# A change to a kernel

A Trainium2 kernel in raw Bass. Each change is traced through the code before it is run; then its result is given, and at the end why.

## The inputs

From the reference program:

~~~python
D_MODEL = 1024
BATCH = 1
SEQ = 512
DEPTH = 1
HEAD_DIM = 64
A_HEADS = 4
A_VDIM = 2 * HEAD_DIM
B_HEADS = 8
B_KV_HEADS = 2
B_WINDOW = 128
C_HEADS = 8
C_KV_HEADS = 2
CMP_BLOCK = 32
CMP_STRIDE = 16
CMP_HIDDEN = 256
SEL_BLOCK = 64
N_SELECT = 16
C_WINDOW = 512
MIX_WIDTH = B_HEADS * HEAD_DIM
N_BRANCH = 3
D_FF = 4 * D_MODEL
NUM_BUCKETS = 32
MAX_DISTANCE = 128
TOTAL_HEADS = A_HEADS + B_HEADS + C_HEADS
Q_BLOCK = 128
SEL_Q_BLOCK = 64
NEG_INF = -1e30
FORCE_BONUS = 1e4
EPS = 1e-6
SPLIT_SIZES = (
    A_HEADS * 2 * HEAD_DIM,
    A_HEADS * 2 * HEAD_DIM,
    A_HEADS * A_VDIM,
    B_HEADS * HEAD_DIM,
    B_KV_HEADS * HEAD_DIM,
    B_KV_HEADS * HEAD_DIM,
    C_HEADS * HEAD_DIM,
    6 * C_KV_HEADS * HEAD_DIM,
    C_HEADS * 3,
    N_BRANCH * D_MODEL,
)
IN_COLS = sum(SPLIT_SIZES)
DEPTH_2 = 2
CHUNK = 64
LEFT_CHUNKS = 8
BAND = (LEFT_CHUNKS + 1) * CHUNK
N_HEADS_A = 8
N_HEADS_C = 8
WIDTH_A = N_HEADS_A * HEAD_DIM
WIDTH_C = N_HEADS_C * HEAD_DIM
N_MOD = 9
def setup_inputs(seed=0):
    out = dict(first_inputs(seed))
    for name, value in second_inputs(seed + 1).items():
        if name != "x":
            out[name + "_2"] = value
    return out
def setup_inputs(seed=0):
    import zlib
    import numpy as np
    out = dict(_drawn_inputs(seed))
    spreads = {}
    factors = {'diff_lambda': 8.0,
     'sinks': 8.0,
     'b_ada_2': 3.755,
     'norm_gain_2': 4.495,
     'qk_gain_2': 8.0,
     'rel_bias_2': 8.0,
     'pool_scale_2': 8.0}
    for name, (base, spread) in spreads.items():
        noise = np.random.default_rng([zlib.crc32(name.encode()), seed]).standard_normal(out[name].shape)
        drawn = base * np.exp(spread * noise) if base else spread * noise
        out[name] = __import__('jax').numpy.asarray(drawn.astype(out[name].dtype))
    for name, factor in factors.items():
        out[name] = (out[name] * factor).astype(out[name].dtype)
    return out
~~~

## The kernel

This version passes the check below. Parts that the changes do not touch are left out, as marked.

~~~python
import numpy as np
import concourse.bass as bass
from concourse import mybir
from contextlib import ExitStack
from dataclasses import dataclass
F32 = mybir.dt.float32
F32R = mybir.dt.float32r
ACT = mybir.ActivationFunctionType
ALU = mybir.AluOpType
P = 128
S = 512
D = 1024
KC = D // P
TB = S // P
EPS = 1e-6
HALF = 64
CMP_N = 31
# ... lines 18 to 25 left out
ADA = 2
ADA_FIRST, ADA_ALL = 3 * KC // ADA, 9 * KC // ADA
ADA_PART = 9
MODS = 72
# ... lines 30 to 35 stand in the diff
SM_N = 65 + 2 * 2 * HALF
LY = dict(gain=0, b_ada=24, pool=96, pool_scale=608, qk=612, f_bias=616)
LY_N = 617
CS = dict(ident=0, pair_ones=128, tri=256, window=384, chunk=512, cmask=640, valid=764, inv_count=765)
CS_N = 765 + 64
ROOTS = dict(model=(1 / D, EPS), query=(1.0, HALF * EPS), key=(1 / HALF, EPS),
             differential=(1 / (P * (1 - LAM_INIT) ** 2), EPS / (1 - LAM_INIT) ** 2))
SCORE_BANKS, T_BANKS, SUM_BANK, O_BANK = (0, 1), (2, 3), 4, 5
# ... lines 44 to 54 left out
TOTAL = {}
PIECES = []
RING = []
SETS = []
HELD = {}
READY = {}
# ... lines 61 to 64 left out
ROOTED = [0]
# ... lines 66 to 69 left out
def tick(name, n=1):
    TOTAL[name] = TOTAL.get(name, 0) + n
    return TOTAL[name]
# ... lines 73 to 113 left out
def mm(g, c, end, half=-1):
    if c == 0 and half <= 0:
        at = RING_AT.get(g.ring, 0)
        g.bank = g.ring[at % len(g.ring)]
        RING_AT[g.ring] = at + 1
        g.before = take(g.bank)
        while g.before and g.before[0] == "qk_out" and g.before[1] > ROOTED[0]:
            LATER.pop(0)[1]()
        HELD[g.bank] = None
        g.pieces = g.pieces()
    src = g.src if half < 0 else (g.src, half)
    put("mm", g, c, end, [READY.get((src, i)) for i in range(c, end)], max(half, g.half))
    if end == g.n and half != 0:
        if g.ends_piece:
            g.done = ("w_used", tick("w_used", len(g.pieces)) + g.passed_by)
        else:
            g.done = ("block_done", tick("block_done"))
        if g.src == "h":
            H_USED[0] = TOTAL.get("w_used", 0)
        g.after(g)
def dense(kind, key, after, n=KC, src="h", ring=BARE_RING, width=P):
# ... lines 135 to 157 left out
def weave(chain, kind, jobs):
    beats = attend(chain, kind)
    total, weight = sum(job.n for job in jobs if isinstance(job, Group)), sum(w for _, w in beats)
# ... lines 161 to 189 left out
        q.inverses = tick("qk_inverse", PARTS)
# ... lines 191 to 193 left out
        HELD[SUM_BANK] = ("qk_rooted", q.n)
# ... lines 195 to 200 left out
        ROOTED[0] = q.n
# ... lines 202 to 212 left out
        READY[dest] = q.n
        HELD[g.bank] = ("qk_out", q.n)
# ... lines 215 to 217 left out
    HELD[g.bank] = ("plain_out", g.index)
# ... lines 219 to 222 left out
def plain(key, dest, ring, width=P):
# ... lines 224 to 258 left out
def norm_square(m, c, half=-1):
# ... lines 260 to 263 left out
    HELD[b] = ("n_added", n)
# ... lines 265 to 269 left out
    HELD[m.sq[0]] = ("n_rooted", n)
# ... lines 271 to 273 left out
    m.before[half] = take(m.spread)
# ... lines 275 to 281 left out
    HELD[b] = ("h_lo", n)
# ... lines 283 to 286 left out
        HELD[m.spread] = ("n_scaled", n)
# ... lines 288 to 347 left out
class Bias:
    n: int
    kind: str
    layer: int
    pair: int
    freed: int = 0
# ... lines 354 to 373 stand in the diff
    need: int = 0
# ... lines 375 to 386 stand in the diff
V_AT = dict(att_a="v0", att_b="v_bc", att_c="v_bc", att_a2="v0", att_c2="v1")
# ... lines 388 to 403 stand in the diff
def load_bias(n, freed):
    if n < len(BIASES):
        BIASES[n].freed = freed
        BIASES[n].loaded = tick(f"bias_loaded{n % 2}", 16 * TILES[BIASES[n].kind])
        put("bias", BIASES[n])
def mask_bias(n):
# ... lines 410 to 420 stand in the diff
    duos: list
    masks: list
def chain_of(kinds, layer):
    return Chain([u for kind in kinds for u in duos_of(kind, layer)], [])
def attend(chain, kind):
    duos, masks = chain.duos, chain.masks
    n = len(duos)
    own = [j for j in range(n) if duos[j].kind == kind]
    lo, hi = (own[0] if own[0] else -2), own[-1] + 1
    def scores(j):
        if j + 2 < n:
            u = duos[j + 2]
            kind = u.kind
# ... lines 434 to 449 stand in the diff
            u = duos[j]
            u.t_before = [take(b) for b in (T_BANKS[:1] if u.kind in ("att_a", "att_b") else T_BANKS)]
            while any(at and at[0] == "qk_out" and at[1] > ROOTED[0] for at in u.t_before):
# ... lines 453 to 482 left out
    def exps(j):
        if j + 2 < n:
            put("exp", duos[j + 2])
    def low(j):
        if 0 <= j and duos[j].last and duos[j].kind != "att_a":
            put("blow", duos[j])
    def scale(j):
        if j + 2 < n:
# ... lines 491 to 501 stand in the diff
        elif 0 < j == lo:
            out += [(lambda j=j: (turns(j), scores(j), copy(j)), w), (lambda j=j: (exps(j), turns(j + 1)), w),
                    (lambda j=j: (products(j), copy(j + 1)), w), (lambda j=j: (low(j), scale(j)), w)]
        elif kind in ("att_b", "att_c", "att_c2"):
            out += [(lambda j=j: (scores(j), products(j)), w), (lambda j=j: (exps(j), low(j)), w),
# ... lines 507 to 515 left out
        HELD[g.bank] = ("cmp_copied", 1)
# ... lines 517 to 526 left out
        at = RING_AT[ring]
        RING_AT[ring] = at + 1
        g = Group("cmpo", 1, "", ring, P, None, None, bank=ring[at % len(ring)])
        g.before = take(g.bank)
        for name in ("cmp_out", "cmp_sq", "vc_done", "cmp_sum", "cmp_inv", "cmp_root", "kc_done"):
            tick(name)
        HELD[g.bank] = ("kc_done", 1)
# ... lines 534 to 562 left out
        HELD[g.bank] = READY[("a", slot)] = ("act_lo", n)
# ... lines 564 to 566 left out
        HELD[g.bank] = ("gated", g.index)
# ... lines 568 to 576 left out
        def after(g, d=d):
# ... lines 578 to 603 left out
    norm.first = norm_chunks(norm, 0)
    for at, _ in enumerate(stretches([half_group(d, 1) for d in range(4, KC)])):
# ... lines 606 to 621 left out
        HELD[b] = ("ada_used", m + 1)
# ... lines 623 to 678 left out
        p.before = [take(b) for b in p.banks]
# ... lines 680 to 694 left out
        HELD[SUM_BANKS[p.side]] = p.ops["P3"].low
# ... lines 696 to 698 left out
        first = which == 0
# ... lines 700 to 754 left out
def ffn(l, n, m, nxt):
    at = 0
    stop = ADA_PART * {(0, 0): 4, (0, 1): 6, (1, 0): 8, (1, 1): 0}[l, n]
    for part, chunks in enumerate(FFN_PARTS):
        first = 0
        if part == 0:
# ... lines 761 to 764 left out
            first = 4
# ... lines 766 to 781 left out
def pool_steps(g, ring):
    def shift(step):
        put("pshift", g, step)
    def last():
# ... lines 786 to 788 left out
        at = RING_AT[ring]
# ... lines 790 to 794 left out
        HELD[b] = READY[("br_b", g)] = ("pool_lo", n)
# ... lines 796 to 802 left out
def layer(l, m):
# ... lines 804 to 845 left out
    after = new_norm((1, 0), *FFN_NORM) if l == 0 else None
# ... lines 847 to 855 left out
def plan():
    put("prep")
    tick("first_loaded", 32)
    tick("prep_loaded", 32)
    tick("late_loaded", 48)
# ... lines 861 to 867 stand in the diff
        norm_square(m, c)
    q = [normed(("aq", i), "query", ("small", "gain", 0), ("r0", i)) for i in range(4)]
    k = [normed(("ak", i), "key", ("small", "gain", 1), ("r0", 4 + i)) for i in range(4)]
# ... lines 871 to 885 left out
    weave(chain, "att_a", [ks[0]] + b + ks[1:] + token_groups(("vbc",), V_BC, "v_bc", ring)
          + [lambda: put("gates", TOTAL["plain_out"])])
# ... lines 888 to 907 left out
def with_operands():
    place, free, gone = 0, set(), set()
    def ready():
        nonlocal place
        while place < len(RING) and (place < NH or place - NH in free):
            one = RING[place]
# ... lines 914 to 932 left out
class Engine:
    def __init__(self, eng, sem, chain):
        self.e, self.sem, self.chain, self.n, self.seen = eng, sem, chain, 0, {}
    def wait_ge(self, name, n):
        if n > self.seen.get(name, 0):
            self.e.wait_ge(self.sem[name], n)
            self.seen[name] = n
# ... lines 940 to 942 left out
    def settle(self):
        self.n += 1
        self.e.wait_ge(self.sem[self.chain], self.n)
def build(nc, x_in, weights, ada, first_small, layer_small, biases, lam_in, c_in, consts, out):
    ctx = ExitStack()
    with ctx:
        def sb(name, shape, dt=F32):
            return ctx.enter_context(nc.sbuf_tensor(name, shape, dt))
# ... lines 951 to 960 left out
        cst = sb("cst", [P, CS_N])
# ... lines 962 to 966 left out
        zeros = sb("zeros", [P, KC])
        plain_res = sb("plain_res", [P, 2])
        shift_d = sb("shift_d", [P, 2, 3, KC // 2])
        n_root = sb("n_root", [P, TB])
        n_inv = sb("n_inv", [P, TB])
# ... lines 972 to 981 stand in the diff
        tri_16 = sb("tri_16", [P, P], mybir.dt.bfloat16)
        eps_t = sb("eps_t", [P, len(ROOTS)])
        def at(name, kb, shape, dt=F32):
            assert kb * 1024 + int(np.prod(shape[1:])) * 4 <= ARENA_KB * 1024, name
            return nc.alloc_sbuf_tensor_at(name, shape, dt, offset=first_byte + int(kb * 1024))
        region = {n: at(n, 16 * i, [P, 8, S]) for i, n in enumerate(("r0", "r1", "r2"))}
# ... lines 988 to 995 left out
        values = dict(v0=v0, v1=v1, v_bc=v_bc)
        bias_t = at("bias_t", 82, [P, 2, 2, S])
        pt_sb = at("pt_sb", 90, [P, 2, S])
        sig_t = at("sig_t", 94, [P, 2, S])
        s_sb = at("s_sb", 98, [P, 4, S])
# ... lines 1001 to 1024 left out
        psum = ctx.enter_context(nc.psum_tensor("psum", [P, 8 * S], F32))
# ... lines 1026 to 1028 left out
        def bank(b, n=S):
            return psum[:, b * S:b * S + n]
        def col(t, c, n=1):
            return t[:, c:c + n]
        def columns(half):
            return slice(0, S) if half < 0 else slice(half * S // 2, (half + 1) * S // 2)
        def blocks(half):
            return range(TB) if half < 0 else range(half * TB // 2, (half + 1) * TB // 2)
        def sink_of(u):
            return int(u.kind == "att_b")
# ... lines 1039 to 1059 left out
        ident = cst[:, CS["ident"]:CS["ident"] + P]
# ... lines 1061 to 1077 left out
        def high_of(op):
            return w_hi[:, op.place % NH, 0:QUARTER]
        def low_of(op):
            return w_hi[:, op.place % NH, QUARTER:2 * QUARTER]
# ... lines 1082 to 1087 stand in the diff
        names = SEMS + [f"loaded{i}" for i in range(NR)] + ["act_chain", "dve_chain", "pool_chain", "out_done"]
        sem = {n: ctx.enter_context(nc.semaphore(n)) for n in names}
        block = ctx.enter_context(nc.Block())
        @block.sync
        def _(sp):
# ... lines 1093 to 1105 left out
            for d in range(KC):
                E.wait_ge("x_added", TOTAL["x_added"] - KC + d + 1)
# ... lines 1108 to 1110 left out
        def _(pool):
# ... lines 1112 to 1159 left out
            for step in STEPS:
                what, one = step[0], step[1] if len(step) > 1 else None
# ... lines 1162 to 1168 left out
        def _(pe):
            E = Engine(pe, sem, None)
            mm = nc.tensor.matmul
# ... lines 1172 to 1175 left out
            def products(g, c0, end, needs, half):
                cs = columns(half)
                for c in range(c0, end):
# ... lines 1179 to 1184 left out
                    first, last = c == 0, c == g.n - 1
# ... lines 1186 to 1193 left out
                    else:
                        E.wait_ge("w_lo", PIECES[p].n)
                        hi, lo = operands[g.src]
# ... lines 1197 to 1208 left out
            def product(op):
# ... lines 1210 to 1227 left out
                for k in range(KC // 2):
                    if what in ("P1", "P2", "P3"):
                        c, cs = k + KC // 2 * (what != "P1"), columns(int(what == "P3"))
                        hi, lo = h_hi[:, c, cs], h_lo[:, c, cs]
                    else:
                        E.wait_ge("t_lo", m.sums + k + 1)
                        j = dict(P5=0, P6=1, P7=2, P4=3)[what]
                        hi, lo = t_hi[:, k, j, :], t_lo[:, k, j, :]
# ... lines 1236 to 1254 left out
            def root_sum(q):
                E.wait_ge("qk_squared", q.n)
                E.wait_at(q.sum_before)
                lhs = ones[:] if q.what == "differential" else pair_ones
                mm(bank(SUM_BANK), lhs, sq_t[:, q.n % 2, :], start=True, stop=True).then_inc(sem["qk_summed"], 1)
            def score(u):
# ... lines 1261 to 1279 stand in the diff
                for before in u.t_before:
                    E.wait_at(before)
# ... lines 1282 to 1316 stand in the diff
                E.wait_at(g.before)
                for kv in (0, 1):
                    for half in (0, 1):
                        for hid in (0, 1):
                            c, x0 = SM["w2"] + (2 * kv + hid) * HALF, kv * HALF + half * CMP_N
# ... lines 1322 to 1371 left out
        def _(act):
# ... lines 1373 to 1379 left out
            def norm_high(m, c, half):
# ... lines 1381 to 1387 left out
                fn(h_hi[:, c, columns(half)], norm_tile(m, c, half), ACT.Identity,
                   bias=norm_coefs(m.which)[1][:, c:c + 1]).then_inc(sem["h_hi"], 1)
# ... lines 1390 to 1393 left out
            def operand(op):
                gate, up = SETS[op.pair.made // 8]
# ... lines 1396 to 1416 left out
            def sums_high(m, k):
                E.wait_ge("t_sum", m.sums + k + 1)
                E.wait_ge("product_done", m.products)
                fn(t_hi[:, k, :, :], t_new[:, k % 2, :, :], ACT.Copy, scale=-1.0).then_inc(sem["t_hi"], 1)
            def root_square(q):
                if q.n > 2:
                    E.wait_ge("qk_summed", q.n - 2)
                if q.what == "differential":
                    E.wait_ge("pv", q.src.n)
# ... lines 1426 to 1430 left out
                if q.what == "differential":
                    fn(region["r0"][:, q.dest[1], :], src, ACT.Copy).then_inc(sem["oa_copied"], 1)
            def root(q):
# ... lines 1434 to 1444 left out
                fn(r, r, ACT.Exp, scale=-0.5).then_inc(sem["act_chain"], 1)
# ... lines 1446 to 1448 left out
            def plain(g, dest):
                E.wait_at(g.done)
                if dest[0] == "f":
                    fn(f_t[:, 0, :], psum[0:8, g.bank * S:(g.bank + 1) * S], ACT.Copy).then_inc(sem["plain_out"], 1)
                elif dest[0] in values:
                    fn(values[dest[0]][:, dest[1], :], bank(g.bank, g.width), ACT.Copy).then_inc(sem["plain_out"], 1)
# ... lines 1455 to 1488 stand in the diff
                    step = 2 * P if u.kind == "att_b" else S
                    src = psum[0:rows, T_BANKS[0] * S:T_BANKS[0] * S + 2 * step]\
                        .rearrange("p (a n) -> p a n", a=2)[:, :, 0:w]
                    to = pt_sb[0:rows, :, 0:w]
                fn(to, src, ACT.Copy).then_inc(sem["pt_copied"], 1)
            def bias(b):
                if b.freed:
                    E.wait_ge("row_min", b.freed)
                if b.kind == "att_c2":
                    E.wait_ge("cum_stored", 16 * (b.layer + 1))
                for t in range(TILES[b.kind]):
# ... lines 1500 to 1504 left out
                    act.dma_start(bias_t[:, b.n % 2, t, :], src).then_inc(sem[f"bias_loaded{b.n % 2}"], 16)
            def forget():
# ... lines 1507 to 1510 left out
                fn(f_t[:, 1, :], f_t[:, 1, :], ACT.Exp, scale=-1.0).then_inc(sem["act_chain"], 1)
                E.settle()
                fn(f_t[:, 1, :], f_t[:, 1, :], ACT.Ln, bias=1.0).then_inc(sem["forget_act"], 2)
                forgets[0] += 1
            forgets = [0]
            for step in STEPS:
                what = step[0]
                if what == "prep":
# ... lines 1519 to 1523 left out
                    act.dma_start(cst[:, 0:P], consts[:, 0:P]).then_inc(sem["first_loaded"], 16)
# ... lines 1525 to 1606 left out
                elif what == "gate":
# ... lines 1608 to 1613 left out
                    scale = -1.0 if isinstance(g, Result) and g.negative else 1.0
# ... lines 1615 to 1640 left out
                elif what == "pool":
                    _, g, b, _, n = step
                    scale = lay[:, (n - 1) // 4, LY["pool_scale"] + g:LY["pool_scale"] + g + 1]
# ... lines 1644 to 1647 left out
        def _(dve):
            E = Engine(dve, sem, "dve_chain")
# ... lines 1650 to 1671 left out
                    .then_inc(sem["dve_chain"], 1)
                E.settle()
                v.scalar_tensor_tensor(t[1], n_out[:, c, far], shift[:, c:c + 1], t[0], ALU.add, ALU.subtract)\
                    .then_inc(sem["dve_chain"], 1)
                v.scalar_tensor_tensor(t[2], n_out[:, k, far], apart[:, k:k + 1], n_out[:, c, far], ALU.subtract,
                                       ALU.subtract).then_inc(sem["dve_chain"], 1)
# ... lines 1678 to 1707 left out
            def operand(op):
                gate, up = SETS[op.pair.made // 8]
# ... lines 1710 to 1719 left out
            def inverse(q, part):
                w = S // PARTS
                r, mean = rs_t[:, q.n % 2, :], bank(SUM_BANK)
                if q.logs and part == 0:
                    E.wait_ge("qk_squares", q.squares)
                    v.scalar_tensor_tensor(mean, mean, -0.5, rs_t[:, (q.n + 1) % 2, :], ALU.mult, ALU.mult)\
                        .then_inc(sem["dve_chain"], 1)
                    E.settle()
                elif q.logs:
                    v.scalar_tensor_tensor(r, mean, 1.5, r, ALU.add, ALU.mult).then_inc(sem["qk_rooted"], 1)
                    E.wait_ge("qk_rooted", q.n)
                else:
                    r = rs_t[:, q.n % 2, part * w:(part + 1) * w]
                    E.wait_ge("qk_rooted", q.n)
                    v.reciprocal(r, r).then_inc(sem["qk_inverse"], 1)
            def root_out(q):
                r = rs_t[:, q.n % 2, :]
                E.wait_ge("qk_inverse", q.inverses)
                E.wait_ge("prep_loaded", 32)
                where, chunk = q.dest
                if q.what == "differential":
                    o = bank(SUM_BANK)
                    E.wait_ge("oa_copied", chunk + 1)
                    v.scalar_tensor_tensor(o, region["r0"][:, chunk, :], gain_of(q.gain), r, ALU.mult, ALU.mult)\
                        .then_inc(sem["qk_out"], 1)
                    E.wait_ge("br_hi", q.out)
                    v.tensor_tensor(branch["br_a"][:, 4 + chunk, :], o, branch["br_a"][:, chunk, :].bitcast(F32),
                                    ALU.subtract).then_inc(sem["br_lo"], 1)
                    return
# ... lines 1749 to 1755 stand in the diff
                    E.wait_ge("bias_masked", u.bias.masked)
                if u.n > 2:
# ... lines 1758 to 1803 stand in the diff
                if kv == 0:
                    v.memset(cmp_x[:, :, :, 2 * CMP_N:HALF], 0.0).then_inc(sem["dve_chain"], 1)
                    E.settle()
                for half in (0, 1):
                    for g in (0, 1):
                        v.tensor_copy(cmp_t[half * HALF:(half + 1) * HALF, kv, g, 0:S - 1],
                                      src[g * HALF:(g + 1) * HALF, half:half + S - 1]).then_inc(sem["dve_chain"], 1)
                        E.settle()
                pos = small[:, SM["pos"] + kv * CMP_STRIDE:SM["pos"] + (kv + 1) * CMP_STRIDE]
                for g in (0, 1):
                    for part in (0, 1):
# ... lines 1815 to 1821 left out
                        else:
                            ins.then_inc(sem["dve_chain"], 1)
                            E.settle()
            def cmp_key(g):
                E.wait_ge("cmp_sum", 1)
                v.tensor_scalar(cmp_s[:, 1, :], bank(SUM_BANK, CMP_N), 1.0 / HALF, EPS, ALU.mult, ALU.add)\
                    .then_inc(sem["dve_chain"], 1)
                E.settle()
                v.reciprocal(cmp_s[:, 1, :], cmp_s[:, 1, :]).then_inc(sem["cmp_inv"], 1)
                E.wait_ge("cmp_root", 1)
                v.scalar_tensor_tensor(kc_sb[:], bank(g.bank, CMP_N), col(small, SM["gain"] + 5), cmp_s[:, 0, :],
                                       ALU.mult, ALU.mult).then_inc(sem["kc_done"], 1)
            def merge(g, d, mode):
# ... lines 1835 to 1837 left out
                if mode == "set":
                    v.scalar_tensor_tensor(m, sig, 1.0, y, ALU.add, ALU.mult).then_inc(sem["y_read"], 1)
                    return
                v.scalar_tensor_tensor(y, sig, 1.0, y, ALU.add, ALU.mult).then_inc(sem["dve_chain"], 1)
# ... lines 1842 to 1863 left out
                    .then_inc(sem["dve_chain"], 1)
                E.settle()
                v.tensor_tensor(shift_d[:, l, n, :], mod[:, l, c + KC // 2:c + KC], mod[:, l, c:c + KC // 2], ALU.subtract)\
                    .then_inc(sem["dve_chain"], 1)
# ... lines 1868 to 1870 left out
                    .then_inc(sem["dve_chain"], 1)
                E.settle()
                v.tensor_scalar(res[:, l, n, :], mod[:, l, c + 2 * KC:c + 3 * KC], 0.5, None, ALU.mult)\
                    .then_inc(sem["dve_chain"], 1)
# ... lines 1875 to 1881 left out
                v.tensor_copy(dst[:, 0:sh], src[:, 0:sh]).then_inc(sem["dve_chain"], 1)
                E.settle()
                v.tensor_tensor(dst[:, sh:S], src[:, sh:S], src[:, 0:S - sh], ALU.add).then_inc(sem["dve_chain"], 1)
# ... lines 1885 to 1889 left out
                v.tensor_tensor(src[:, 0:16], src[:, 0:16], cst[:, w:w + 16], ALU.mult).then_inc(sem["dve_chain"], 1)
                E.settle()
                v.tensor_scalar(src[:, 16:S], src[:, 16:S], 1.0 / 2 ** (g + 1), None, ALU.mult)\
                    .then_inc(sem["dve_chain"], 1)
# ... lines 1894 to 1906 left out
                v.tensor_scalar(f[0], f[0], 0.0, None, ALU.min).then_inc(sem["dve_chain"], 1)
                E.settle()
                v.tensor_tensor(f[0], f[1], f[0], ALU.subtract).then_inc(sem["dve_chain"], 1)
                E.settle()
                v.memset(f[1], 1.0).then_inc(sem["dve_chain"], 1)
# ... lines 1912 to 1915 left out
            for step in STEPS:
                what = step[0]
                if what == "signs":
                    E.wait_ge("prep_loaded", 32)
                    sinks = col(small, SM["sinks"], 8)
                    v.tensor_scalar(sinks, sinks, -1.0, None, ALU.mult).then_inc(sem["dve_chain"], 1)
# ... lines 1922 to 1951 left out
                elif what == "lam":
                    E.wait_ge("late_loaded", 48)
                    for n in (0, 1):
                        v.tensor_tensor_reduce(out=lam_junk[:, n, :], in0=lam_w[:, 2 * n, :], in1=lam_w[:, 2 * n + 1, :],
                                               scale=1.0, scalar=0.0, op0=ALU.mult, op1=ALU.add,
                                               accum_out=lam_t[:, n:n + 1]).then_inc(sem["lam_sums"], 1)
                    v.tensor_copy(ident_16[:], ident).then_inc(sem["dve_chain"], 1)
# ... lines 1959 to 1963 left out
                        .then_inc(sem["dve_chain"], 1)
                    E.settle()
                    v.tensor_scalar(neg_lam[:], neg_lam[:], -LAM_INIT, None, ALU.add).then_inc(sem["dve_chain"], 1)
# ... lines 1967 to 1973 left out
                    v.tensor_scalar(gates[:], gates[:], 0.5, 0.5, ALU.mult, ALU.add).then_inc(sem["dve_chain"], 1)
# ... lines 1975 to 2060 left out
    blocks = {}
# ... lines 2062 to 2071 left out
            blocks["cmp", kv, m] = tiles_of(cmp_w1[0, kv][4 * P * m:4 * P * (m + 1)])
# ... lines 2073 to 2139 left out
    ins = dict(
        x_in=x[0].T.reshape(KC, P, S).transpose(1, 0, 2), weights=weights, ada=ada, first_small=small, layer_small=np.stack(lay),
        biases=np.concatenate([b1, b2]),
        lam_in=np.broadcast_to(diff_lambda[0], (P, 4, HALF)), c_in=np.broadcast_to(c_2, (P, D)), consts=consts)
    ins = {k: arr(v) for k, v in ins.items()}
# ... lines 2145 to 2152 left out
~~~

## The check

Each version is built for the chip and then run in the instruction-level simulator with its race detector on. The run must end, and the outputs must be finite and agree with the reference within bounds. A version can fail by a data race, a semaphore race, a deadlock, NaN or inf, wrong values, a read of memory that it has not written, or a refusal by the build. The simulator fills memory that was never written with NaN and refuses most reads of bytes that still belong to an earlier tile.

## Change 1, to the kernel above

~~~diff
--- before.py
+++ after.py
@@ -30,6 +30,7 @@
 FFN_PARTS = (8, 8, 6)
 TILES = dict(att_a=1, att_b=2, att_c=2, att_a2=2, att_c2=2)
 PARTS = 2
+PARTS_MOST = 3
 ARENA_KB = 106
 TWO = (0, 1)
 SM = dict(mix=0, mlp=8, gain=16, subln=24, sinks=25, pos=33, w2=65)
@@ -354,20 +355,33 @@
     loaded: int = 0
     masked: int = 0
 @dataclass(eq=False)
+class Part:
+    i: int
+    br: str
+    lo: int
+    blocks: int
+    column: int = 0
+    turned: int = 0
+    start: bool = False
+    stop: bool = False
+    @property
+    def width(self):
+        return CMP_N if self.br == "cmp" else self.blocks * P
+    @property
+    def chunks(self):
+        return max(1, self.blocks)
+@dataclass(eq=False)
 class Duo:
     kind: str
     layer: int
     pair: int
-    i: int
-    br: str
-    lo: int
-    blocks: int
-    start: bool
-    stop: bool
+    parts: list
     first: bool
     last: bool
     bias: Bias
     n: int = 0
+    rows: int = 0
+    mapped: int = 0
     s_before: tuple = None
     t_before: tuple = None
     o_before: tuple = None
@@ -375,12 +389,25 @@
     need_v: int = 0
     inv_before: tuple = None
     out: int = 0
+    def __post_init__(self):
+        column = turned = 0
+        for p in self.parts:
+            p.column, p.turned = column, turned
+            column += p.width
+            turned += p.chunks
     @property
     def width(self):
-        return CMP_N if self.br == "cmp" else self.blocks * P
+        return sum(p.width for p in self.parts)
+    @property
+    def chunks(self):
+        return sum(p.chunks for p in self.parts)
     @property
     def at(self):
         return 2 * (self.n % 2)
+    def row(self, p, half):
+        return 2 * PARTS_MOST * (self.n % 2) + 2 * p + half
+    def turn(self, p, half):
+        return self.rows - 2 * len(self.parts) + 2 * p + half + 1
 STAGES = [("att_a", 0), ("att_b", 0), ("att_c", 0), ("att_a2", 0), ("att_c2", 0), ("att_a2", 1), ("att_c2", 1)]
 BIASES = [Bias(4 * n + p, k, l, p) for n, (k, l) in enumerate(STAGES) for p in range(4)]
 Q_AT = dict(att_a="r0", att_b="r1", att_c="r2", att_a2="r0", att_c2="r2")
@@ -388,16 +415,28 @@
 OUT_AT = dict(att_b="br_b", att_c="br_c", att_a2="br_a", att_c2="br_c")
 MASKS = dict(att_a=((3 * P, "tri"),), att_b=((2 * P, "window"), (3 * P, "tri")), att_c=((3 * P, "tri"),),
              att_a2=((3 * P, "chunk"),), att_c2=())
+BLOCKS = dict(att_a=((0, 2), (3,), (1,)), att_b=((0,), (3,), (1,), (2,)), att_a2=((0, 2), (3,), (1,)),
+              att_c2=((0, 2), (3,), (1,)))
+COMPRESSED = dict(win=(0, 1), sel=(2, 3))
+def parts_of(kind):
+    if kind == "att_c":
+        duos = [[Part(i, br, 0, i + 1) for i in own] for own in ((0, 2), (3,), (1,)) for br in ("win", "sel")]
+        for duo in duos[-2:]:
+            duo += [Part(i, "cmp", 0, 0) for i in COMPRESSED[duo[0].br]]
+        return duos
+    los = [max(0, i - 1) if kind == "att_b" else 0 for i in range(TB)]
+    return [[Part(i, "one", los[i], i + 1 - los[i]) for i in own] for own in BLOCKS[kind]]
 def duos_of(kind, layer):
     out = []
     for pair in range(4):
         bias = BIASES[4 * STAGES.index((kind, layer)) + pair]
-        duos = []
-        for i in ((0, 3, 1, 2), (2, 1, 3, 0))[pair % 2]:
-            lo = max(0, i - 1) if kind == "att_b" else 0
-            brs = [("win", i + 1), ("sel", i + 1), ("cmp", 0)] if kind == "att_c" else [("one", i + 1 - lo)]
-            for m, (br, blocks) in enumerate(brs):
-                duos.append(Duo(kind, layer, pair, i, br, lo, blocks, m == 0, m == len(brs) - 1, False, False, bias))
+        parts = parts_of(kind)
+        if pair % 2 and kind != "att_c":
+            parts.reverse()
+        duos = [Duo(kind, layer, pair, own, False, False, bias) for own in parts]
+        for i in range(TB):
+            same = [p for own in parts for p in own if p.i == i]
+            same[0].start = same[-1].stop = True
         duos[0].first = duos[-1].last = True
         out += duos
     return out
@@ -410,11 +449,11 @@
     if n < len(BIASES) and MASKS[BIASES[n].kind]:
         BIASES[n].masked = tick("bias_masked")
         put("mask", BIASES[n])
-def keys_of(u):
+def keys_of(u, p):
     if u.kind == "att_b":
         return ("k5", 0)
     if u.kind == "att_c":
-        return ("k5", 1 if u.br == "sel" else 2)
+        return ("k5", 1 if p.br == "sel" else 2)
     return (Q_AT[u.kind], 4 + u.pair)
 @dataclass(eq=False)
 class Chain:
@@ -434,16 +473,19 @@
             u.n = tick("scores")
             for name in ("probs", "transposed", "pt_copied", "pv"):
                 assert tick(name) == u.n
-            for name in ("row_min", "exps", "inverses"):
-                assert tick(name, 2) == 2 * u.n
+            u.rows = tick("row_min", 2 * len(u.parts))
+            for name in ("exps", "inverses"):
+                assert tick(name, 2 * len(u.parts)) == u.rows
+            if kind == "att_a":
+                u.mapped = tick("first_map", len(u.parts))
             u.s_before = [take(b) for b in SCORE_BANKS]
-            HELD[SCORE_BANKS[0]] = HELD[SCORE_BANKS[1]] = ("probs", u.n) if kind == "att_a" else ("row_min", 2 * u.n)
-            u.need = max(READY[(Q_AT[kind], u.pair)], READY[keys_of(u)])
-            while u.need > ROOTED[0] or u.br == "cmp" and "kc_done" not in TOTAL:
+            HELD[SCORE_BANKS[0]] = HELD[SCORE_BANKS[1]] = ("probs", u.n) if kind == "att_a" else ("row_min", u.rows)
+            u.need = max([READY[(Q_AT[kind], u.pair)]] + [READY[keys_of(u, p)] for p in u.parts])
+            while u.need > ROOTED[0] or any(p.br == "cmp" for p in u.parts) and "kc_done" not in TOTAL:
                 LATER.pop(0)[1]()
             put("score", u)
             if u.last:
-                load_bias(u.bias.n + 2, 2 * u.n)
+                load_bias(u.bias.n + 2, u.rows)
                 masks.append([2, u.bias.n + 2])
     def turns(j):
         if 0 <= j < n:
@@ -491,11 +533,11 @@
             u = duos[j + 2]
             if u.kind == "att_c":
                 u.inv_before = take(SUM_BANK)
-                HELD[SUM_BANK] = ("inverses", 2 * u.n)
+                HELD[SUM_BANK] = ("inverses", u.rows)
             put("prob", u)
     out = []
     for j in range(lo, hi):
-        w = 1 + max([d.blocks for d in duos[max(0, j):j + 3]])
+        w = 1 + max([d.chunks for d in duos[max(0, j):j + 3]])
         if kind == "att_a":
             out += [(lambda j=j: (turns(j), scores(j), copy(j)), w), (lambda j=j: exps(j), w),
                     (lambda j=j: products(j), w), (lambda j=j: (low(j), scale(j)), w)]
@@ -861,7 +903,6 @@
     tick("constants")
     tick("lam_sums", 2)
     tick("lam_exps")
-    tick("first_map", 16)
     m = new_norm(("mix",), *MIX_NORM, WHOLE)
     for c in range(KC):
         READY[("x", c)] = (f"x_loaded{c}", tick(f"x_loaded{c}", 16))
@@ -972,10 +1013,10 @@
         gates = sb("gates", [P, TB, GATES])
         kc_sb = sb("kc_sb", [P, CMP_N])
         vc_sb = sb("vc_sb", [CMP_N, P])
-        row_min = sb("row_min", [P, 4])
-        row_sum = sb("row_sum", [P, 4])
-        row_inv = sb("row_inv", [P, 4])
-        row_scale = sb("row_scale", [P, 4])
+        row_min = sb("row_min", [P, 4 * PARTS_MOST])
+        row_sum = sb("row_sum", [P, 4 * PARTS_MOST])
+        row_inv = sb("row_inv", [P, 4 * PARTS_MOST])
+        row_scale = sb("row_scale", [P, 4 * PARTS_MOST])
         neg_lam = sb("neg_lam", [P, 1])
         lam_t = sb("lam_t", [P, 4])
         ident_16 = sb("ident_16", [P, P], mybir.dt.bfloat16)
@@ -1082,6 +1123,9 @@
         def freed(place):
             one = RING[place - NH]
             return ("w_used", PIECES[one].used + 1) if isinstance(one, int) else ("product_done", one.done)
+        def scores_at(u, p, half):
+            o = SCORE_BANKS[half] * S + p.column
+            return psum[:, o:o + p.width]
         def half_bank(pair, which, right):
             o = pair.banks[which] * S + right * S // 2
             return psum[:, o:o + S // 2]
@@ -1261,19 +1305,23 @@
                 E.wait_ge("qk_out", u.need)
                 for before in u.s_before:
                     E.wait_at(before)
-                if u.br == "cmp":
+                if any(p.br == "cmp" for p in u.parts):
                     E.wait_ge("kc_done", 1)
-                where, chunk = keys_of(u)
-                w, tail = u.width, u.width - P
-                for half in TWO:
-                    rows = slice(half * HALF, (half + 1) * HALF)
-                    q = region[Q_AT[u.kind]][rows, u.pair, u.i * P:(u.i + 1) * P]
-                    k = kc_sb[rows, :] if u.br == "cmp" else region[where][rows, chunk, u.lo * P:u.lo * P + w]
-                    ins = mm(bank(SCORE_BANKS[half], w), q, k, start=True, stop=u.kind != "att_c2")
+                for p in u.parts:
+                    where, chunk = keys_of(u, p)
+                    for half in TWO:
+                        rows = slice(half * HALF, (half + 1) * HALF)
+                        q = region[Q_AT[u.kind]][rows, u.pair, p.i * P:(p.i + 1) * P]
+                        if p.br == "cmp":
+                            k = kc_sb[rows, :]
+                        else:
+                            k = region[where][rows, chunk, p.lo * P:p.lo * P + p.width]
+                        ins = mm(scores_at(u, p, half), q, k, start=True, stop=u.kind != "att_c2", skip_group_check=True)
                 if u.kind == "att_c2":
-                    for half in TWO:
-                        b = SCORE_BANKS[half] * S + tail
-                        ins = mm(psum[:, b:b + P], ident_16[:], tri_16[:], start=False, stop=True)
+                    for p in u.parts:
+                        for half in TWO:
+                            ins = mm(scores_at(u, p, half)[:, p.width - P:p.width], ident_16[:], tri_16[:], start=False,
+                                     stop=True, skip_group_check=True)
                 ins.then_inc(sem["scores"], 1)
             def turn(u):
                 E.wait_ge("probs", u.n)
@@ -1282,35 +1330,36 @@
                 for half in TWO[:1] if u.kind == "att_a" else TWO:
                     s = s_sb[:, u.at + half, sink_of(u):]
                     o = T_BANKS[0] * S + half * 2 * P if u.kind in ("att_a", "att_b") else T_BANKS[half] * S
-                    if u.br == "cmp":
-                        ins = nc.tensor.transpose(psum[0:CMP_N, o:o + P], s[:, 0:CMP_N], ident)
-                    for b in range(u.blocks):
-                        ins = nc.tensor.transpose(psum[:, o + b * P:o + (b + 1) * P], s[:, b * P:(b + 1) * P], ident)
+                    for p in u.parts:
+                        for b in range(p.chunks):
+                            rows, c, t = CMP_N if p.br == "cmp" else P, p.column + b * P, o + (p.turned + b) * P
+                            ins = nc.tensor.transpose(psum[0:rows, t:t + P], s[:, c:c + rows], ident)
                 ins.then_inc(sem["transposed"], 1)
             def pv(u):
                 E.wait_at(u.o_before)
                 E.wait_ge("plain_out", u.need_v)
                 E.wait_ge("pt_copied", u.n)
-                v, o = values[V_AT[u.kind]], O_BANK * S + u.i * P
-                if u.br == "cmp":
+                if any(p.br == "cmp" for p in u.parts):
                     E.wait_ge("vc_done", 1)
-                    for half in TWO:
-                        rows = slice(half * HALF, (half + 1) * HALF)
-                        ins = mm(psum[rows, o:o + P], vc_sb[:, rows], pt_sb[0:CMP_N, half, 0:P], start=u.start,
-                                 stop=u.stop)
-                    ins.then_inc(sem["pv"], 1)
-                    return
-                c = {"att_b": 0, "att_c": P if u.br == "sel" else 2 * P}.get(u.kind, u.pair * P)
-                for b in range(u.blocks):
-                    first, last = u.start and b == 0, u.stop and b == u.blocks - 1
-                    if u.kind == "att_a":
-                        ins = mm(psum[:, o:o + P], v[:, u.lo + b, c:c + P], pt_sb[:, 0, b * P:(b + 1) * P], start=first,
-                                 stop=last)
-                        continue
-                    for half in TWO:
-                        rows = slice(half * HALF, (half + 1) * HALF)
-                        ins = mm(psum[rows, o:o + P], v[:, u.lo + b, c + half * HALF:c + (half + 1) * HALF],
-                                 pt_sb[:, half, b * P:(b + 1) * P], start=first, stop=last)
+                v = values[V_AT[u.kind]]
+                for p in u.parts:
+                    o = O_BANK * S + p.i * P
+                    c = {"att_b": 0, "att_c": P if p.br == "sel" else 2 * P}.get(u.kind, u.pair * P)
+                    for b in range(p.chunks):
+                        first, last = p.start and b == 0, p.stop and b == p.chunks - 1
+                        at_b = slice((p.turned + b) * P, (p.turned + b + 1) * P)
+                        if u.kind == "att_a":
+                            ins = mm(psum[:, o:o + P], v[:, p.lo + b, c:c + P], pt_sb[:, 0, at_b], start=first, stop=last,
+                                     skip_group_check=True)
+                            continue
+                        for half in TWO:
+                            rows = slice(half * HALF, (half + 1) * HALF)
+                            if p.br == "cmp":
+                                values_b, probs = vc_sb[:, rows], pt_sb[0:CMP_N, half, at_b]
+                            else:
+                                values_b = v[:, p.lo + b, c + half * HALF:c + (half + 1) * HALF]
+                                probs = pt_sb[:, half, at_b]
+                            ins = mm(psum[rows, o:o + P], values_b, probs, start=first, stop=last, skip_group_check=True)
                 ins.then_inc(sem["pv"], 1)
             def cmp_out(g):
                 E.wait_ge("cmp_copied", 1)
@@ -1455,34 +1504,34 @@
                 else:
                     fn(region[dest[0]][:, dest[1], :], bank(g.bank), ACT.Copy).then_inc(sem["plain_out"], 1)
             def exps(u):
-                w = u.width + sink_of(u)
-                for half in TWO:
-                    E.wait_ge("row_min", 2 * u.n - 1 + half)
-                    s, r = s_sb[:, u.at + half, 0:w], u.at + half
-                    to = bank(SCORE_BANKS[1], w) if u.kind == "att_a" and half else s
-                    ins = fn(to, s, ACT.Exp, scale=-1.0, bias=row_min[:, r:r + 1], accum_out=row_sum[:, r:r + 1])
-                    ins.then_inc(sem["exps"], 1)
+                for n, p in enumerate(u.parts):
+                    for half in TWO:
+                        E.wait_ge("row_min", u.turn(n, half))
+                        s, r = s_sb[:, u.at + half, p.column:p.column + p.width + sink_of(u)], u.row(n, half)
+                        to = scores_at(u, p, half) if u.kind == "att_a" and half else s
+                        fn(to, s, ACT.Exp, scale=-1.0, bias=row_min[:, r:r + 1], accum_out=row_sum[:, r:r + 1])\
+                            .then_inc(sem["exps"], 1)
             def prob(u):
-                r, o = u.at, sink_of(u)
+                o = sink_of(u)
                 factor = row_scale if u.kind == "att_c" else row_inv
-                E.wait_ge("inverses", 2 * u.n - 1)
-                if u.kind == "att_a":
-                    s = s_sb[:, r, 0:u.width]
-                    fn(s, s, ACT.Copy, scale=factor[:, r:r + 1])
-                    E.wait_ge("inverses", 2 * u.n)
-                    fn(row_scale[:, r + 1:r + 2], row_inv[:, r + 1:r + 2], ACT.Copy, scale=neg_lam[:])\
-                        .then_inc(sem["first_map"], 1)
-                    return
-                for half in TWO:
-                    E.wait_ge("inverses", 2 * u.n - 1 + half)
-                    s = s_sb[:, r + half, o:o + u.width]
-                    ins = fn(s, s, ACT.Copy, scale=factor[:, r + half:r + half + 1])
-                ins.then_inc(sem["probs"], 1)
+                for n, p in enumerate(u.parts):
+                    for half in TWO:
+                        E.wait_ge("inverses", u.turn(n, half))
+                        r = u.row(n, half)
+                        if u.kind == "att_a" and half:
+                            fn(row_scale[:, r:r + 1], row_inv[:, r:r + 1], ACT.Copy, scale=neg_lam[:])\
+                                .then_inc(sem["first_map"], 1)
+                            continue
+                        s = s_sb[:, u.at + half, o + p.column:o + p.column + p.width]
+                        ins = fn(s, s, ACT.Copy, scale=factor[:, r:r + 1])
+                if u.kind != "att_a":
+                    ins.then_inc(sem["probs"], 1)
             def copy(u):
                 E.wait_ge("transposed", u.n)
                 if u.n > 1:
                     E.wait_ge("pv", u.n - 1)
-                rows, w = (CMP_N, P) if u.br == "cmp" else (P, u.width)
+                w = u.chunks * P
+                rows = CMP_N if all(p.br == "cmp" for p in u.parts) else P
                 if u.kind == "att_a":
                     src, to = psum[:, T_BANKS[0] * S:T_BANKS[0] * S + w], pt_sb[:, 0, 0:w]
                 else:
@@ -1749,7 +1798,7 @@
                 v.scalar_tensor_tensor(region[where][:, chunk, :], bank(q.src.bank), gain_of(q.gain), r,
                                        ALU.mult, ALU.mult).then_inc(sem["qk_out"], 1)
             def minima(u):
-                w, r, o = u.width, u.at, sink_of(u)
+                o = sink_of(u)
                 if u.kind == "att_c2":
                     E.wait_ge(f"bias_loaded{u.bias.n % 2}", u.bias.loaded)
                 else:
@@ -1758,46 +1807,49 @@
                     E.wait_ge("transposed", u.n - 2)
                 if o:
                     sinks = small[:, SM["sinks"] + 2 * u.pair:SM["sinks"] + 2 * u.pair + 2]
-                    v.tensor_copy(s_sb[:, r:r + 2, 0:1], sinks.unsqueeze(2)).then_inc(sem["dve_chain"], 1)
+                    v.tensor_copy(s_sb[:, u.at:u.at + 2, 0:1], sinks.unsqueeze(2)).then_inc(sem["dve_chain"], 1)
                     E.settle()
                 E.wait_ge("scores", u.n)
-                for half in TWO:
-                    s = s_sb[:, r + half, o:]
-                    if u.br == "cmp":
-                        c = CS["cmask"] + u.i * CMP_N
-                        tile = cst[:, c:c + CMP_N]
-                    else:
-                        c = 0 if u.kind == "att_c2" else (TB - 1 - u.i + u.lo) * P
-                        tile = bias_t[:, u.bias.n % 2, half if TILES[u.kind] == 2 else 0, c:c + w]
-                    ins = v.tensor_tensor_reduce(out=s[:, 0:w], in0=bank(SCORE_BANKS[half], w), in1=tile, scale=-1.0,
-                                                 scalar=sinks[:, half:half + 1] if o else 3e38, op0=ALU.add,
-                                                 op1=ALU.min, accum_out=row_min[:, r + half:r + half + 1])
-                    ins.then_inc(sem["row_min"], 1)
+                for n, p in enumerate(u.parts):
+                    for half in TWO:
+                        r = u.row(n, half)
+                        if p.br == "cmp":
+                            c = CS["cmask"] + p.i * CMP_N
+                            tile = cst[:, c:c + CMP_N]
+                        else:
+                            c = 0 if u.kind == "att_c2" else (TB - 1 - p.i + p.lo) * P
+                            tile = bias_t[:, u.bias.n % 2, half if TILES[u.kind] == 2 else 0, c:c + p.width]
+                        v.tensor_tensor_reduce(out=s_sb[:, u.at + half, o + p.column:o + p.column + p.width],
+                                               in0=scores_at(u, p, half), in1=tile, scale=-1.0,
+                                               scalar=sinks[:, half:half + 1] if o else 3e38, op0=ALU.add,
+                                               op1=ALU.min, accum_out=row_min[:, r:r + 1]).then_inc(sem["row_min"], 1)
             def inverses(u):
-                r = u.at
                 if u.kind == "att_c":
                     E.wait_at(u.inv_before)
-                for half in TWO:
-                    E.wait_ge("exps", 2 * u.n - 1 + half)
-                    total, at = row_sum[:, r + half:r + half + 1], r + half
-                    if u.kind != "att_c":
-                        v.reciprocal(row_inv[:, at:at + 1], total).then_inc(sem["inverses"], 1)
-                        continue
-                    inv = bank(SUM_BANK)[:, at:at + 1]
-                    v.reciprocal(inv, total).then_inc(sem["dve_chain"], 1)
-                    E.settle()
-                    c = 6 * u.pair + {"cmp": 0, "sel": 1, "win": 2}[u.br] + 3 * half
-                    gate, factor = gates[:, u.i, c:c + 1], row_scale[:, at:at + 1]
-                    if u.br == "cmp" and u.i == 0:
-                        v.scalar_tensor_tensor(factor, inv, col(cst, CS["valid"]), gate, ALU.mult, ALU.mult)\
-                            .then_inc(sem["inverses"], 1)
-                        continue
-                    v.tensor_tensor(factor, inv, gate, ALU.mult).then_inc(sem["inverses"], 1)
+                for n, p in enumerate(u.parts):
+                    for half in TWO:
+                        E.wait_ge("exps", u.turn(n, half))
+                        at = u.row(n, half)
+                        total = row_sum[:, at:at + 1]
+                        if u.kind != "att_c":
+                            v.reciprocal(row_inv[:, at:at + 1], total).then_inc(sem["inverses"], 1)
+                            continue
+                        inv = bank(SUM_BANK)[:, at:at + 1]
+                        v.reciprocal(inv, total).then_inc(sem["dve_chain"], 1)
+                        E.settle()
+                        c = 6 * u.pair + {"cmp": 0, "sel": 1, "win": 2}[p.br] + 3 * half
+                        gate, factor = gates[:, p.i, c:c + 1], row_scale[:, at:at + 1]
+                        if p.br == "cmp" and p.i == 0:
+                            v.scalar_tensor_tensor(factor, inv, col(cst, CS["valid"]), gate, ALU.mult, ALU.mult)\
+                                .then_inc(sem["inverses"], 1)
+                            continue
+                        v.tensor_tensor(factor, inv, gate, ALU.mult).then_inc(sem["inverses"], 1)
                 if u.kind == "att_a":
-                    E.wait_ge("first_map", u.n)
-                    s, w = s_sb[:, r, 0:u.width], u.width
-                    v.scalar_tensor_tensor(s, bank(SCORE_BANKS[1], w), row_scale[:, r + 1:r + 2], s, ALU.mult,
-                                           ALU.add).then_inc(sem["probs"], 1)
+                    for n, p in enumerate(u.parts):
+                        E.wait_ge("first_map", u.mapped - len(u.parts) + n + 1)
+                        s, r = s_sb[:, u.at, p.column:p.column + p.width], u.row(n, 1)
+                        ins = v.scalar_tensor_tensor(s, scores_at(u, p, 1), row_scale[:, r:r + 1], s, ALU.mult, ALU.add)
+                    ins.then_inc(sem["probs"], 1)
             def cmp_gather(kv):
                 E.wait_ge("plain_out", READY["k5", 3 + kv])
                 src = region["k5"][:, 3 + kv, :]
~~~

### Trace

1. Hunks in order.
 - `PARTS_MOST = 3`: new constant.
 - `Part` is new. `Duo` loses `i/br/lo/blocks/start/stop` and gains `parts`, `rows`, `mapped`, `chunks`, `row`, `turn`.
 - `BLOCKS`, `COMPRESSED`, `parts_of`, `duos_of`: one duo may hold several query blocks, and `start`/`stop` are set per query block.
 - `keys_of(u, p)`: key source per part.
 - `attend`: ticks of `row_min`, `exps`, `inverses`, `first_map`; HELD of banks 0, 1, 4; `load_bias`; beat weight.
 - `plan`: `tick("first_map", 16)` removed.
 - `row_min`, `row_sum`, `row_inv`, `row_scale`: 4 to 12 columns.
 - `scores_at`: a column slice of score bank 0 or 1.
 - PE `score`, `turn`, `pv`: loops over parts, banks 0 to 3 and 5, `skip_group_check=True`.
 - ACT `exps`, `prob`; DVE `minima`, `inverses`: loops over parts; ACT `copy`: still one copy per duo, its width from `u.chunks`.

2. Shapes.
 - att_a, att_a2 and att_c2 give (0,2) = 128 + 384 = 512 columns, (3) = 512, (1) = 256. Each fits a 512-column bank and an `s_sb` row of S.
 - att_b holds single parts of at most 256 columns plus one sink column, 257 in all.
 - att_c gives (0,2) win, (0,2) sel, (3) win, (3) sel, then (1) win + cmp 0, 1 and (1) sel + cmp 2, 3. The last two are 256 + 31 + 31 = 318 columns and 2 + 1 + 1 = 4 chunks, so 512 transposed columns.
 - The largest row index is `6*1 + 2*2 + 1` = 11, inside 12. The four small buffers grow by 32 bytes each.

3. Counts. For the first att_a duo, parts 0 and 2 make `u.rows` = 4, and `turn(0,0)` = 4 - 4 + 0 + 0 + 1 = 1, `turn(1,1)` = 4. The second duo (3) has rows 6, with turns 5 and 6. `minima`, `exps`, `inverses` and `prob` each step once per part and half, so the counts match. `first_map` ticks 2 + 1 + 1 = 4 per pair, 16 over four pairs, which equals the removed constant. `u.mapped - len(u.parts) + n + 1` gives 1 and 2 in the first duo.

4. Could att_a deadlock between ACT and DVE? DVE does all reciprocals of the duo before `E.wait_ge("first_map", ...)`. ACT `prob` waits only for those reciprocals and for nothing DVE issues later. No cycle. `probs` rises once per duo, on the last `ins` in both branches.

5. Slot reuse. `minima` waits `transposed` at `u.n - 2` before it rewrites `s_sb[:, u.at + half]`. That transpose waited for `probs`, which follows the old reads of `row_min` and `row_sum` in the same slot. Closed by `E.wait_ge("transposed", u.n - 2)`.

6. Transposes and the mixed copy. For duo 5 of an att_c pair, cmp parts write only rows 0 to 30 at t-columns 256 and 384, while `rows` becomes 128 since not every part is cmp. Rows 31 to 127 are therefore copied stale. Have they been written? The same pair's duo (0,2) transposed 4 full chunks, 512 columns, into both T banks. They are written and finite, and `pv` reads only `pt_sb[0:CMP_N, half, at_b]`. Closed.

7. Do ACT and DVE now meet in a score bank? In att_a duo (0,2), DVE issues minima p0h0, p0h1, p1h0, p1h1 without a wait on ACT. ACT waits `row_min` 2 and then runs exp p0h1 into `scores_at(u, p, 1)`, bank 1 columns 0 to 127. DVE's p1h1 reads bank 1 columns 128 to 511. The bytes are disjoint, but nothing orders the two. Before the change the exp write followed the only DVE read of that bank. The Trainium skill's PSUM page says two engines in one bank and quadrant at once raise a collision even at disjoint columns. By rough timing, ACT's 128-element write tends to fall while DVE works 384 elements in bank 0, so an actual meeting is possible rather than certain. This stands as a possible bank-conflict finding.

8. Score accumulation for att_c2. Every part first issues `mm(scores_at(u, p, half), q, k, start=True, stop=u.kind != "att_c2", ...)`; then a second loop adds `ident_16 x tri_16` with `start=False`. Duo (0,2), bank 0:
 - part 0, start, columns 0 to 127: bits there set;
 - part 2, start, columns 128 to 511: the zero region is the whole 2 KiB bank in the written quadrants, so part 0's bits are cleared and its data kept;
 - mask for part 0 at columns 0 to 127, `start=False`: bits are clear, so it overwrites;
 - mask for part 2 at columns 384 to 511: bits set, it adds.
 The PSUM page states exactly this: a second `first_mm` clears the first group's bits, so that group's next matmul overwrites, with no error. Query block 0's q·k scores are replaced by the triangular mask, in both halves and every pair. Before the change each bank held one group at a time. `skip_group_check=True` only lifts a check; it does not keep the bits.

9. Output accumulation for att_c in bank 5 meets the same rule. `duos_of` sets start on the first part of each block and stop on the last. Order for one pair:
 - duo 1: win 0 starts at columns 0 to 127, then win 2 starts at 256 to 383 and clears block 0's bits;
 - duo 2: sel 0, no start, overwrites win 0; sel 2 adds;
 - duo 3: win 3 starts and clears all bits; duo 4: sel 3 adds;
 - duo 5: win 1 starts and clears again; cmp 0 overwrites block 0; cmp 1 adds;
 - duo 6: sel 1 adds; cmp 2 overwrites block 2; cmp 3 overwrites block 3.
 Blocks 0, 2 and 3 end with only their compressed branch. The halves write partitions 0 to 63 and 64 to 127, separate quadrants, so both suffer alike. Previously all three branches of a block ran before the next block's start.

10. The other kinds in bank 5: att_a duo (0,2) finishes part 0 (one block, start and stop) before part 2 starts, and reversing the duos for odd pairs keeps whole groups. No loss there.

11. Is the damage finite? The overwritten locations hold finite mask values or products, and sums of exps stay positive, since a tri row keeps its minimum at a finite value. No NaN follows from steps 8 and 9.

12. Ranking. The lost partial sums of steps 8 and 9 occur on every schedule: att_c loses window and selected branches for three of four query blocks, and att_c2 loses block 0's scores. Step 7 is earlier in the program but touches disjoint bytes and needs the two accesses to be judged by bank; it is the main rival. The forecast is wrong, finite values.

Verdict before the run: it gives wrong values (chance of passing: 4 in 100).

### Result

The version failed with a data race.

~~~text
PsumBankConflict: PSUM bank conflict (core 0): Activation WRITE(psum) and the earlier DVE READ(psum) both use PSUM bank 1, partitions 0-31, and nothing orders them: the earlier instruction is DVE instruction #65 and engine Activation is only synchronized with DVE instructions through #62.
Prior Instruction I-31095 : DVE TENSOR_TENSOR_REDUCE_ADD_MIN out=[dt.float32@s_sb_66_set+1664:[[2048, 128], [1, 384]], dt.float32@row_min_set+9:[[12, 128], [1, 1]]] in=[dt.float32@psum_set+640:[[4096, 128], [1, 384]], dt.float32@bias_t_63_set+128:[[2048, 128], [1, 384]], 300000000000000000000000000000000000000, -1] isa_opcode=174 verify=True op_name=TENSOR_TENSOR_REDUCE_ADD_MIN rd1_en=True subdim=0 shape=CustomDveShape.TTSS imm2=0.0 row=2 perf_max=0 stateful=False 
Current Instruction I-25697 : ACT Activation wait:S[row_min]>=2 out=[dt.float32@psum_set+512:[[4096, 128], [1, 128]], dt.float32@row_sum_set+7:[[12, 128], [1, 1]]] in=[dt.float32@s_sb_66_set+1536:[[2048, 128], [1, 128]], dt.float32@row_min_set+7:[[12, 128], [1, 1]], -1, 0] func=ActivationFunctionType.Exp  update:S[exps]++1
~~~

## Trying a fix

Step 7 found it: Activation's exp at psum+512 (`row_min` column 7, released by `row_min`>=2) meets DVE #65's read at psum+640 (column 9); Activation knows DVE only through #62. A repair can order bank-1 writes after all the duo's minima, and must also mend the faults of steps 8 and 9.

~~~diff
--- before.py
+++ after.py
@@ -437,5 +437,6 @@
         for i in range(TB):
             same = [p for own in parts for p in own if p.i == i]
-            same[0].start = same[-1].stop = True
+            same[0].start = kind != "att_c" or same[0] is parts[0][0]
+            same[-1].stop = True
         duos[0].first = duos[-1].last = True
         out += duos
@@ -1318,6 +1319,5 @@
                             k = region[where][rows, chunk, p.lo * P:p.lo * P + p.width]
                         ins = mm(scores_at(u, p, half), q, k, start=True, stop=u.kind != "att_c2", skip_group_check=True)
-                if u.kind == "att_c2":
-                    for p in u.parts:
+                    if u.kind == "att_c2":
                         for half in TWO:
                             ins = mm(scores_at(u, p, half)[:, p.width - P:p.width], ident_16[:], tri_16[:], start=False,
@@ -1507,5 +1507,5 @@
                 for n, p in enumerate(u.parts):
                     for half in TWO:
-                        E.wait_ge("row_min", u.turn(n, half))
+                        E.wait_ge("row_min", u.rows if u.kind == "att_a" and half else u.turn(n, half))
                         s, r = s_sb[:, u.at + half, p.column:p.column + p.width + sink_of(u)], u.row(n, half)
                         to = scores_at(u, p, half) if u.kind == "att_a" and half else s
~~~

`u.rows` covers every read of bank 1 by the duo's minima, and DVE issues them without waiting for its exps, so no cycle arises. In att_c2 each mask now follows its own product before the next start. In att_c one start per pair and half clears bank 5; later blocks overwrite clear bits, then add. No semaphore total or space changes. The remaining risk lies in schedule lines left out and in the mixed copy's stale rows. Chance of passing: 84 in 100.

The patched version passed the check.

The pass confirms that the three hunks together satisfy the check; none was tested alone, and the patched version was not run on a chip. The longer wait cures the missing order in bank 1. It gives up the overlap of the half-1 exponential of part 0, and of what ACT issues behind it, with the later parts' minima. The att_c2 and att_c hunks keep the packing. No further place to mend shows in the printed lines.

## Why change 1 failed

The rule that decides is that two engines in one PSUM bank and the same partitions must be ordered, even over disjoint columns; it is the message's own. Before the change each duo had one reduction per half, and the wait of `2 * u.n - 1 + half` put the write after the duo's only reduction that read bank 1.

The Trainium skill's PSUM page agrees that disjoint columns still collide, so a chip is exposed whenever the two accesses overlap in time.

The trace in hindsight. Step 7 found the exact pair, yet closed with "an actual meeting is possible rather than certain", and step 12 ranked it below the lost sums. Step 7 weighed a rough timing guess, with element counts but no times behind it, and step 12 leaned on the disjoint bytes, although step 7 had already named the rule that goes by bank. The forecast of wrong values therefore named the wrong failure. Step 7's "the only DVE read of that bank" is also too broad: the old `inverses` read bank 1 again for att_a, after its waits on `exps`. The detector needs only a missing order, and `E.wait_ge("row_min", u.turn(n, half))` leaves the later part's half-1 reduction uncounted on every schedule. Att_a also runs first, and outputs are compared only after the run ends.

Steps 8 and 9 follow from the code and the PSUM page, but the failing run stopped before it could show them. The patched version no longer has those orders: each att_c2 mask follows its own product, and att_c clears bank 5 once per pair and half. Its pass fits both steps but does not prove either alone.

Step 11's finite tri mask is assumed; the mask's values are not printed.

To carry over. When several parts are packed into one PSUM bank, check that any two accesses by different engines to that bank in the same 32-partition quadrant are ordered, one way or the other, whichever part's columns each touches, and rank a missing wait by the absence of order rather than by guessed timing.
